# A change to a kernel

A Trainium2 kernel in Tile for eight cores. Each change is traced through the code before it is run; then its result is given, and at the end why.

## The inputs

From the reference program:

~~~python
D_MODEL = 1024
BATCH = 1
SEQ = 256
DEPTH = 4
N_MIXERS = 3
MEM_LEN = 256
EPS = 1e-6
DA_HEADS = 8
DA_QK_DIM = 64
DA_V_DIM = 2 * DA_QK_DIM
Q_BLOCK = 128
REL_BUCKETS = 32
REL_MAX_DIST = 128
HG_EXPAND = 128
HG_HEADS = D_MODEL // HG_EXPAND
HG_V_DIM = D_MODEL // HG_HEADS
HG_CHUNK = 64
SG_CHUNK = 128
SG_GROUPS = 8
SG_WIDTH = D_MODEL
SG_GROUP_DIM = SG_WIDTH // SG_GROUPS
CA_HEADS = 4
CA_HEAD_DIM = D_MODEL // CA_HEADS
D_FF = int(math.ceil(8 * D_MODEL / 3 / 256)) * 256
N_A = (DEPTH + 2) // 3
N_B = (DEPTH + 1) // 3
N_C = DEPTH // 3
kernel_name = "hybrid_diffattn_hgrn2_gmlp_trunk"
_drawn_inputs = setup_float32
def setup_float32(seed: int = 0) -> dict:
    key = jax.random.key(0)
    k = jax.random.split(key, 32)
    f32 = jnp.float32
    def nrm(kk, shape, scale):
        return jax.random.normal(kk, shape, f32) * scale
    def gain(kk, shape):
        return 1.0 + nrm(kk, shape, 0.02)
    D = D_MODEL
    return {
        "x": nrm(k[0], (BATCH, SEQ, D), 1.0),
        "mem": nrm(k[1], (BATCH, MEM_LEN, D), 1.0),
        "rel_bias": nrm(k[2], (DA_HEADS, REL_BUCKETS), 0.5),
        "norm_mix": gain(k[3], (DEPTH, D)),
        "norm_cross": gain(k[4], (DEPTH, D)),
        "norm_ffn": gain(k[5], (DEPTH, D)),
        "norm_mem": gain(k[6], (D,)),
        "norm_final": gain(k[7], (D,)),
        "da_w_in": nrm(k[8], (N_A, D, 3 * D), D ** -0.5),
        "da_w_out": nrm(k[9], (N_A, D, D), D ** -0.5),
        "da_lq1": nrm(k[10], (N_A, DA_QK_DIM), 0.1),
        "da_lk1": nrm(k[11], (N_A, DA_QK_DIM), 0.1),
        "da_lq2": nrm(k[12], (N_A, DA_QK_DIM), 0.1),
        "da_lk2": nrm(k[13], (N_A, DA_QK_DIM), 0.1),
        "da_subln": gain(k[14], (N_A, DA_V_DIM)),
        "hg_w_in": nrm(k[15], (N_B, D, 4 * D), D ** -0.5),
        "hg_w_out": nrm(k[16], (N_B, D, D), D ** -0.5),
        "hg_lower_bounds": nrm(k[17], (DEPTH, HG_HEADS * HG_EXPAND), 0.5),
        "hg_onorm": gain(k[18], (N_B, HG_V_DIM)),
        "sg_w_in": nrm(k[19], (N_C, D, 2 * SG_WIDTH), D ** -0.5),
        "sg_w_out": nrm(k[20], (N_C, SG_WIDTH, D), SG_WIDTH ** -0.5),
        "sg_vnorm": gain(k[21], (N_C, SG_WIDTH)),
        "sg_w_s": nrm(k[22], (N_C, SG_GROUPS, SG_CHUNK, SG_CHUNK), SG_CHUNK ** -0.5),
        "sg_b_s": 1.0 + nrm(k[23], (N_C, SG_GROUPS, SG_CHUNK), 0.1),
        "ca_w_q": nrm(k[24], (DEPTH, D, D), D ** -0.5),
        "ca_w_kv": nrm(k[25], (DEPTH, D, 2 * D), D ** -0.5),
        "ca_w_o": nrm(k[26], (DEPTH, D, D), D ** -0.5),
        "ffn_w_gu": nrm(k[27], (DEPTH, D, 2 * D_FF), D ** -0.5),
        "ffn_w_down": nrm(k[28], (DEPTH, D_FF, D), D_FF ** -0.5),
    }
def setup_float32(seed=0):
    import zlib
    import numpy as np
    out = dict(_drawn_inputs(seed))
    spreads = {}
    factors = {'norm_cross': 8.0,
     'norm_mem': 8.0,
     'norm_final': 2.861,
     'da_subln': 2.945,
     'hg_lower_bounds': 4.333,
     'hg_onorm': 6.032,
     'sg_vnorm': 8.0}
    for name, (base, spread) in spreads.items():
        noise = np.random.default_rng([zlib.crc32(name.encode()), seed]).standard_normal(out[name].shape)
        drawn = base * np.exp(spread * noise) if base else spread * noise
        out[name] = __import__('jax').numpy.asarray(drawn.astype(out[name].dtype))
    for name, factor in factors.items():
        out[name] = (out[name] * factor).astype(out[name].dtype)
    return out
def setup_inputs():
    return {k: jnp.asarray(v).astype(jnp.bfloat16) for k, v in setup_float32(0).items()}
~~~

## The kernel

This version passes the check below. Parts that the changes do not touch are left out, as marked.

~~~python
import math
import numpy as np
import concourse.bass as bass
from concourse import mybir
F32 = mybir.dt.float32
F32R = mybir.dt.float32r
F16 = mybir.dt.float16
BF16 = mybir.dt.bfloat16
ACT = mybir.ActivationFunctionType
ALU = mybir.AluOpType
AX = mybir.AxisListType
NC = 8
# ... lines 13 to 59 left out
    for tt in range(2):
# ... lines 61 to 66 left out
def kernel(tc, ins, outs):
# ... lines 68 to 70 left out
    mm = nc.tensor.matmul
    V_ = nc.vector
    S_ = nc.scalar
    P_ = nc.gpsimd
    with ExitStack() as es:
        cst = es.enter_context(tc.sbuf_pool(name="cst", bufs=1))
        wp = es.enter_context(tc.sbuf_pool(name="wp", bufs=1))
        wk = es.enter_context(tc.sbuf_pool(name="wk", bufs=1))
# ... lines 79 to 82 left out
        def ps(shape=(128, 512), dt=F32):
            cnt[0] += 1
            return pp.tile(list(shape), dt, name=f"ps{cnt[0]}", tag="ps")
# ... lines 86 to 96 left out
        mem_sb = wk.tile([128, 2, 1024], BF16, name="mem_sb", tag="MK")
# ... lines 98 to 107 left out
        P_.dma_start(out=growm[0:32, :], in_=ins["norm_mix"].rearrange("i (c p) -> (i c) p", p=128))
        P_.dma_start(out=growm[32:40, :], in_=ins["norm_mem"].rearrange("(c p) -> c p", p=128))
# ... lines 110 to 114 left out
        def warm(n, after=None):
            p = psf()
            def go():
                for _ in range(n):
                    mm(p[:], lhsT=ones_b[:, 0:128], rhs=ones_b[:], start=True, stop=True)
            if after is None:
                go()
            else:
                with tc.issue_after(after.ins):
                    go()
# ... lines 125 to 138 left out
        for k, nm in enumerate(("da_lq1", "da_lk1", "da_lq2", "da_lk2")):
# ... lines 140 to 145 left out
        for k, nm in ((1, "norm_cross"), (2, "norm_ffn")):
            P_.dma_start(out=grow[k * 32 : (k + 1) * 32, :], in_=ins[nm].rearrange("i (c p) -> (i c) p", p=128))
        P_.dma_start(out=grow[116:118, :], in_=ins["da_subln"][:, :])
        P_.dma_start(out=grow[96:104, :], in_=ins["norm_final"].rearrange("(c p) -> c p", p=128))
        P_.dma_start(out=grow[112:116, :], in_=ins["hg_lower_bounds"][:, :])
        P_.dma_start(out=grow[118:119, :], in_=ins["hg_onorm"][:, :])
        P_.dma_start(out=grow[119:120, :], in_=ins["sg_vnorm"][:, :])
# ... lines 153 to 171 left out
        def cols(dst, src):
            ld(dst, src.rearrange("(c p) n -> p c n", p=128))
        def load_in(src, nk, nm):
            w = wp.tile([128, 8, 512], BF16, name=f"win{nm}", tag="wmix")
            for k in range(nk):
                cols(w[:, :, k * 128 : (k + 1) * 128], src[:, bass.ds(pid * 128 + k * 1024, 128)])
            return w
        def load_full(src, nm, tag):
            w = wp.tile([128, 8, 1024], BF16, name=f"{tag}{nm}", tag="wbig", bufs=3)
            for c in range(0, 8, 2):
                cols(w[:, c : c + 2], src[c * 128 : (c + 2) * 128, :])
            return w
        def load_kv(i):
            w = wp.tile([128, 8, 256], BF16, name=f"wkv{i}", tag="wkv")
            for k in range(2):
# ... lines 187 to 193 stand in the diff
            cols(wd[:, 0:2, :], ins["ffn_w_down"][i, 0:256, :])
            ld(wd[0:96, 2, :], ins["ffn_w_down"][i, 256:352, :])
            return wgu, wd
        mix_src = [("da_w_in", 0, 3), ("hg_w_in", 0, 4), ("sg_w_in", 0, 2), ("da_w_in", 1, 3)]
        mix_out = [("da_w_out", 0), ("hg_w_out", 0), ("sg_w_out", 0), ("da_w_out", 1)]
        def load_win(i):
            nm, j, nk = mix_src[i]
            return load_in(ins[nm][j], nk, f"m{i}")
# ... lines 202 to 211 left out
        wkv = [None] * 4
        wkv[0] = load_kv(0)
# ... lines 214 to 228 left out
        def make_gT():
            pt = psf([128, 128], BF16)
            nc.tensor.transpose(pt[:], grow[:], idb[:])
            V_.tensor_copy(gT[:], pt[:])
# ... lines 233 to 242 left out
        def raw_in(src, gk, H, nm):
            for pc in range(2):
                cs = slice(4 * pc, 4 * pc + 4)
                p = psf([128, 4, 256], BF16)
                for j in range(4):
                    c = 4 * pc + j
                    for a in range(2):
                        nc.tensor.transpose(
                            p[:, j, a * 128 : (a + 1) * 128], src[:, a, c * 128 : (c + 1) * 128], idb[:]
                        )
                t32 = wk.tile([128, 4, 256], F32, name=f"t32{nm}{pc}", tag=("hE", "hAM")[pc])
                for j in range(4):
                    g = gc(gk + 4 * pc + j, 1)
                    if j % 2:
                        S_.activation(t32[:, j], p[:, j], ACT.Copy, scale=g)
                    else:
                        V_.tensor_scalar(t32[:, j], p[:, j], g, None, op0=ALU.mult)
                S_.copy(H[:, 0, cs], t32[:])
                last_v[0] = V_.tensor_tensor(H[:, 1, cs], t32[:], H[:, 0, cs], op=ALU.subtract)
        def raw_rstd(src, nm):
            ss = wk.tile([128, 2], F32, name=f"ss{nm}")
            rc = cst.tile([128, 2], F32, name=f"rcol{nm}")
            for a in range(2):
                junk = wk.tile([128, 1024], BF16, name=f"junk{nm}{a}", tag="junk")
                S_.activation(junk[:], src[:, a], ACT.Square, accum_out=ss[:, a : a + 1])
            rstd_from(rc[:], ss[:], 1024.0)
            R = cst.tile([128, 256], F32, name=f"R{nm}")
            p = psf()
            for a in range(2):
                dg = wk.tile([128, 128], F32, name=f"dg{nm}{a}", tag="dg", bufs=2)
                P_.tensor_scalar(dg[:], idf[:], rc[:, a : a + 1], None, op0=ALU.mult)
                mm(p[:, a * 128 : (a + 1) * 128], lhsT=ones_f[:], rhs=dg[:], start=True, stop=True)
            S_.copy(R[:], p[:, :256])
            return R, rc
        H0 = wk.tile([128, 2, 8, 256], F16, name="H0", tag="H")
        raw_in(x_sb, 0, H0, "x")
        xlast = last_v[0]
        R0, rc0 = raw_rstd(x_sb, "x")
        xres = cst.tile([128, 8, 32], F32, name="xres")
        def own_x():
            p = psf([128, 8, 32], BF16)
# ... lines 284 to 290 stand in the diff
            for pc in range(2):
                cs = slice(4 * pc, 4 * pc + 4)
                g = bc(gc(gk + 4 * pc, 4), 32)
                if hl == 1:
                    V_.tensor_tensor(pay[:, 0, cs], xres[:, cs], g, op=ALU.mult)
                else:
                    V_.tensor_tensor(xg[:, cs], xres[:, cs], g, op=ALU.mult)
                    S_.copy(pay[:, 0, cs], xg[:, cs])
                    V_.tensor_tensor(pay[:, 1, cs], xg[:, cs], pay[:, 0, cs], op=ALU.subtract)
                S_.activation(sq[:, cs], xres[:, cs], ACT.Square)
            r32 = row_rstd(sq, nm)
            H = wk.tile([128, hl, 8, 256], F16, name=f"H{nm}", tag="H")
            R = wk.tile([128, 8, 32], F32, name=f"R{nm}", tag="R256", bufs=2)
            dsts = [
                H[:, h, 4 * pc : 4 * pc + 4].rearrange("p c (r t) -> p c r t", t=32) for pc in range(2) for h in range(hl)
            ]
            srcs = [pay[:, h, 4 * pc : 4 * pc + 4] for pc in range(2) for h in range(hl)]
            n = len(dsts)
            with tc.collective(replica_groups=G8, shared_outs=dsts + [R[:]], sems=n + 1, stream="ag") as cc:
                incs = [
                    cc.remote_dma_broadcast_einops(dsts[k], srcs[k], remote_sem=cc.sems[k], repeat="R p c t -> S p c R t")
                    for k in range(n)
                ]
                ir = cc.remote_dma_broadcast_einops(R[:], r32[:], remote_sem=cc.sems[n], repeat="R p t -> S p R t")
# ... lines 315 to 320 stand in the diff
            for c in range(8):
                mm(p[:, :32], lhsT=ones_b[:, 0:128], rhs=sq[:, c], start=(c == 0), stop=(c == 7))
            r32 = wk.tile([128, 32], F32, name=f"r32{nm}", tag="r32", bufs=2)
# ... lines 324 to 326 left out
        def col_of(R, nm):
            p = psf()
            for a in range(2):
                mm(p[:, a : a + 1], lhsT=R[0:1, a * 128 : (a + 1) * 128], rhs=ones_f[0:1, 0:1], start=True, stop=True)
            c = wk.tile([128, 2], F32, name=f"rcol{nm}", tag="rcol")
            V_.tensor_copy(c[:], p[:, :2])
            return c
        inp = [None]
        def in_proj(p, w, H, hl, pcs=(0, 1), first=True, last=True):
            for pc in pcs:
                for h in range(hl):
                    for c in range(4 * pc, 4 * pc + 4):
                        inp[0] = mm(
                            p,
                            lhsT=w(c),
                            rhs=H[:, h, c, :],
                            start=(c == 0 and h == 0 and first),
                            stop=(c == 7 and h == hl - 1 and last),
                        )
        def in_proj_tok(p, w, H, hl, tt, pcs=(0, 1)):
            for pc in pcs:
                for c in range(4 * pc, 4 * pc + 4):
                    for h in range(hl):
                        inp[0] = mm(
                            p,
                            lhsT=H[:, h, c, tt * 128 : tt * 128 + 128],
                            rhs=w(c),
                            start=(c == 0 and h == 0),
                            stop=(c == 7 and h == hl - 1),
                        )
        def mixer_out(o32, hl, wm, nm, after=None, partial=False, on_split=None):
            if partial:
                hT = wk.tile([128, 256], F16, name=f"so{nm}", tag="so")
                S_.copy(hT[:], o32)
                outp[0] = sum_out([(wm, hT[:])], nm, after, lat=0)
                return
            so = wk.tile([128, 8, hl, 32], F16, name=f"so{nm}", tag="so")
            ov = o32.rearrange("p (s t) -> p s t", t=32)
            x = S_.copy(so[:, :, 0], ov)
            if hl == 2:
                x = V_.tensor_tensor(so[:, :, 1], ov, so[:, :, 0], op=ALU.subtract)
            if on_split:
                on_split(x)
            mo = wk.tile([128, 8, hl, 32], F16, name=f"mo{nm}", tag="mo")
            d = mo[:].rearrange("p r h t -> p r (h t)")
            with tc.collective(replica_groups=G8, shared_outs=[d], sems=1, stream="a2a") as cc:
                inc = cc.remote_dma_broadcast_einops(
                    d, so[:].rearrange("p s h t -> p s (h t)"), remote_sem=cc.sems[0], rearrange="R p S f -> S p R f"
                )
                cc.wait_inc(cc.sems[0], inc, acquire=[d])
            if after:
                with tc.issue_after(cc.last_trigger.ins):
                    after()
            outp[0] = None
            local_proj(wm, [mo[:, :, h] for h in range(hl)])
        outp = [None]
        def local_proj(w, rhs, first=None):
# ... lines 384 to 405 left out
        def head_norm(oT, gain_ap, extra, nm):
            sq = wk.tile([128, 256], F32R, name=f"hsq{nm}", tag="hsq")
            S_.activation(sq[:], oT, ACT.Square)
            p = ps()
            mm(p[:, :256], lhsT=ones_r[:], rhs=sq[:], start=True, stop=True)
            r = wk.tile([128, 256], F32, name=f"hr{nm}", tag="hr")
            rstd_from(r[:], p[:, :256], 128.0)
            o32 = wk.tile([128, 256], F32, name=f"o32{nm}", tag="o32")
            V_.scalar_tensor_tensor(o32[:], oT, gain_ap, r[:], op0=ALU.mult, op1=ALU.mult)
            if extra is not None:
                V_.tensor_tensor(o32[:], o32[:], extra, op=ALU.mult)
# ... lines 417 to 427 stand in the diff
                V_.tensor_tensor(k32[:], p[:, :256], Rm[:], op=ALU.mult)
                S_.copy(pay[:, 0], k32[:])
# ... lines 430 to 436 stand in the diff
                    in_proj_tok(p[:, a * 128 : (a + 1) * 128], lambda c: w[:, c, 128:256], Hm, 2, a)
                    S_.activation(v32[:, a], p[:, a * 128 : (a + 1) * 128], ACT.Copy, scale=rcm[:, a : a + 1])
                vf = v32[:].rearrange("p a d -> p (a d)")
                S_.copy(pay[:, 2], vf)
                if hlv == 2:
                    P_.tensor_tensor(pay[:, 3], vf, pay[:, 2], op=ALU.subtract)
        def kv_send(i, hl, hlv):
            pay = kvst[i]
            KT = wk.tile([128, 2, 8, 256], F16, name=f"KT{i}", tag="KT")
            VV = wk.tile([128, 2, 8, 2, 128], F16, name=f"VV{i}", tag="VV")
            ks = [(KT[:, h], pay[:, h]) for h in range(hl)]
            ks += [(VV[:, h].rearrange("p r a d -> p r (a d)"), pay[:, 2 + h]) for h in range(hlv)]
            with tc.collective(
                replica_groups=G8, shared_outs=[k[0] for k in ks], sems=len(ks), stream="kv"
            ) as cc:
                incs = [
                    cc.remote_dma_broadcast_einops(d, s, remote_sem=cc.sems[k], repeat="R p f -> S p R f")
                    for k, (d, s) in enumerate(ks)
                ]
                for k, (d, s) in enumerate(ks):
                    cc.wait_inc(cc.sems[k], incs[k], acquire=[d])
            KV[i] = (KT, VV)
        kvst = [None] * 4
        KV = [None] * 4
        def ca(i, hx, hl, hlp, hlv):
            KT, VV = KV[i]
            wq, wo = wqs[i], wos[i]
# ... lines 464 to 467 left out
            gk = 32 + i * 8
            pq = ps()
# ... lines 470 to 492 left out
            rb = r32[:].unsqueeze(1).to_broadcast([128, 8, 32])
            pqv = pq[:, :256].rearrange("p (m t) -> p m t", t=32)
            if hl == 1:
                V_.tensor_tensor(qT[:, 0], pqv, rb, op=ALU.mult)
            else:
                q32 = wk.tile([128, 8, 32], F32, name=f"q32{nm}", tag="q32")
                V_.tensor_tensor(q32[:], pqv, rb, op=ALU.mult)
                S_.copy(qT[:, 0], q32[:])
                V_.tensor_tensor(qT[:, 1], q32[:], qT[:, 0], op=ALU.subtract)
            pl = ps()
# ... lines 503 to 509 stand in the diff
                        start=(k == 0),
# ... lines 511 to 516 stand in the diff
            pdt = F32 if hlp == 2 else F16
            P = wk.tile([128, 256], F32, name=f"P{nm}", tag="P")
            S_.activation(P[:], pl[:, :256], ACT.Exp, bias=st[:, 1:2], scale=0.0625, accum_out=st[:, 2:3])
            V_.reciprocal(st[:, 3:4], st[:, 2:3])
            Pn = wk.tile([128, 256], pdt, name=f"Pn{nm}", tag=f"Pn{hlp}")
            V_.tensor_scalar(Pn[:], P[:], st[:, 3:4], None, op0=ALU.mult)
            pt = ps((128, 256), pdt)
# ... lines 524 to 555 left out
        def ffn(i, mid=None, tail=None):
            wgu, wd = wff
            nm = f"f{i}"
            H, R = gather(64 + i * 8, 1, nm)
            with tc.issue_after(last_exp[0].ins):
                S_.preload_act_table_set("silu_and_others")
            if mid:
                mid()
# ... lines 564 to 587 stand in the diff
            rc = wk.tile([128, 2, 8, 4, 32], F16, name=f"rc{nm}", tag="rc")
            po = [ps() for _ in range(4)]
            n = len(parts)
            for ks in [k for k in (range(0, n - lat), range(n - lat, n)) if len(k)]:
                for c2 in range(4):
                    for j in range(2):
                        c = c2 * 2 + j
                        for k in ks:
                            x = mm(
# ... lines 597 to 604 left out
            for c2 in range(4):
# ... lines 606 to 608 left out
                if j == 0:
                    last = S_.copy(dst, iv)
# ... lines 611 to 616 left out
            with tc.collective(replica_groups=G8, shared_outs=dd, sems=2, stream="a2f") as cc:
                incs = [
                    cc.remote_dma_broadcast_einops(
                        dd[pc],
                        src[:, pc].rearrange("p s c t -> p s (c t)"),
                        remote_sem=cc.sems[pc],
# ... lines 623 to 626 left out
                for pc in range(2):
                    cc.wait_inc(cc.sems[pc], incs[pc], acquire=[dd[pc]])
# ... lines 629 to 631 left out
            first = None
            for pc in range(2):
                p = ps()
                for r in range(8):
                    x = mm(p[:, :128], lhsT=id16[:], rhs=dd[pc][:, r], start=(r == 0), stop=(r == 7))
                    first = first or x
# ... lines 638 to 642 left out
        def da(j, H, R, rcol, hl, cdt, fill, on_split=None):
# ... lines 644 to 654 left out
            V = wk.tile([128, 2, 128], cdt, name=f"dV{nm}", tag="dV")
            if rcol is None:
                rcol = col_of(R, nm)
            AT = wk.tile([128, 2, 256], cdt, name=f"AT{nm}", tag="AT")
            pls = {}
            for qt in range(2):
                nk = 128 * (qt + 1)
                for c in range(2):
                    p = pls[qt, c] = ps()
                    mm(p[:, :nk], lhsT=idb[:], rhs=bias_sb[:, qt, :nk], start=True, stop=False)
                    mm(
                        p[:, :nk],
                        lhsT=qk[c * 64 : (c + 1) * 64, 0, qt * 128 : (qt + 1) * 128],
                        rhs=qk[c * 64 : (c + 1) * 64, 1, :nk],
# ... lines 669 to 681 stand in the diff
                st = wk.tile([128, 8], F32, name=f"dst{nm}{qt}", tag="dst", bufs=2)
                for c in range(2):
                    V_.tensor_reduce(st[:, c : c + 1], pls[qt, c][:, :nk], axis=AX.X, op=ALU.max)
                V_.tensor_scalar(st[:, 2:4], st[:, 0:2], -0.125, None, op0=ALU.mult)
                for c in range(2):
                    S_.activation(
                        A[:, c, :nk], pls[qt, c][:, :nk], ACT.Exp, bias=st[:, 2 + c : 3 + c], scale=0.125,
                        accum_out=st[:, 4 + c : 5 + c],
                    )
                V_.reciprocal(st[:, 6:8], st[:, 4:6])
                V_.tensor_tensor(st[:, 7:8], st[:, 7:8], nlam[:, j : j + 1], op=ALU.mult)
                V_.tensor_scalar(A[:, 0, :nk], A[:, 0, :nk], st[:, 6:7], None, op0=ALU.mult)
                V_.scalar_tensor_tensor(
                    A[:, 0, :nk], A[:, 1, :nk], st[:, 7:8], A[:, 0, :nk], op0=ALU.mult, op1=ALU.add
                )
                pt = ps((128, 256), cdt)
                for kt in range(qt + 1):
                    nc.tensor.transpose(
                        pt[:, kt * 128 : (kt + 1) * 128], A[:, 0, kt * 128 : (kt + 1) * 128], (idf if cdt == F32 else id16)[:]
                    )
                S_.copy(
# ... lines 703 to 717 stand in the diff
            S_.activation(lb[:, 1:5], lb[:, 1:5], ACT.Exp, accum_out=lb[:, 5:6])
            V_.reciprocal(lb[:, 6:7], lb[:, 5:6])
            V_.tensor_tensor(lb[:, 7:8], lb[:, 2:3], lb[:, 6:7], op=ALU.mult)
            V_.tensor_scalar(lb[:, 8:9], lb[:, 7:8], -1.0, 1.0, op0=ALU.mult, op1=ALU.add)
            V_.tensor_scalar(lb[:, 9:10], lb[:, 8:9], -1.0, None, op0=ALU.mult)
            V_.tensor_scalar(lb[:, 10:11], lb[:, 7:8], 1e-19, None, op0=ALU.max)
# ... lines 724 to 742 stand in the diff
            lfT = wk.tile([128, 256], F16, name="hlfT")
            V_.tensor_copy(lfT[:], pt[:])
            E = wk.tile([128, 2, 8, 128], F16, name="hE")
            for tt in range(2):
                for hf in range(2):
                    p = ps()
                    mm(
                        p[:],
                        lhsT=lfT[:, tt * 128 : (tt + 1) * 128],
                        rhs=hsum[:, tt, 4 * hf : 4 * hf + 4, :].rearrange("p l t -> p (l t)"),
                        start=True,
                        stop=True,
                    )
# ... lines 756 to 764 stand in the diff
                sl = slice(tt * 128, (tt + 1) * 128)
                for M_, s_ in ((MK, key), (MQ, q)):
# ... lines 767 to 786 stand in the diff
                for hf in range(2):
                    p = ps()
                    for k in range(4):
                        l = hf * 4 + k
                        if l < 7:
                            mm(p[:, k * 128 : (k + 1) * 128], lhsT=MK[:, tt, l], rhs=MQ[:, tt, l], start=True, stop=True)
                        else:
                            mm(p[:, k * 128 : (k + 1) * 128], lhsT=key[:, sl], rhs=q[:, sl], start=True, stop=True)
# ... lines 795 to 801 left out
            mm(pc[:, :128], lhsT=MK[:, 0, 7], rhs=MQ[:, 1, 7], start=True, stop=True)
            ax = wk.tile([128, 128], F16, name="hax")
            S_.copy(ax[:], pc[:, :128])
            po = ps()
            for tt in range(2):
                lst = [(V[:, h, tt], AM[:, tt, l]) for l in range(8) for h in range(2)]
                if tt == 1:
                    lst += [(V[:, h, 0], ax[:]) for h in range(2)]
                for k, (a, b) in enumerate(lst):
# ... lines 811 to 819 stand in the diff
            vt = wk.tile([128, 2, 128], F32, name="svt", tag="htq")
            vs = wk.tile([128, 2, 2], F32, name="svs")
            junk = wk.tile([128, 128], F32, name="sjunk")
# ... lines 823 to 830 stand in the diff
            vr = wk.tile([128, 8, 2], F32, name="svr")
            with tc.collective(replica_groups=G8, shared_outs=[vr[:]], sems=1, stream="sv") as cc:
                inc = cc.remote_dma_broadcast_einops(vr[:], vs[:, 0, :], remote_sem=cc.sems[0], repeat="R p f -> S p R f")
                cc.wait_inc(cc.sems[0], inc, acquire=[vr[:]])
            pu = ps()
            in_proj(pu[:, :256], lambda c: w[:, c, 0:128], H, 1)
            uT = wk.tile([128, 256], F32, name="suT", tag="htg")
            V_.tensor_tensor(uT[:], pu[:, :256], R, op=ALU.mult)
# ... lines 839 to 846 stand in the diff
            p = ps()
            for tt in range(2):
                V_.tensor_scalar(vn[:, tt, :], vt[:, tt, :], vs[:, 1, tt : tt + 1], None, op0=ALU.mult)
                mm(p[:, tt * 128 : (tt + 1) * 128], lhsT=vn[:, tt, :], rhs=wsT[:], start=True, stop=True)
            V_.scalar_tensor_tensor(
                h32[:].rearrange("p (a t) -> p a t", a=2),
                p[:, :256].rearrange("p (a t) -> p a t", a=2),
                gT[:, 119:120],
                bsb[:].unsqueeze(1).to_broadcast([128, 2, 128]),
                op0=ALU.mult,
# ... lines 857 to 863 stand in the diff
        subg = cst.tile([128, 2], F32, name="subg")
        def make_lam():
            for k in range(2):
                V_.tensor_tensor(lpr[:, k], lq[:, 2 * k], lq[:, 2 * k + 1], op=ALU.mult)
            V_.tensor_reduce(lsum[:], lpr[:], axis=AX.X, op=ALU.add)
            S_.activation(lsum[:], lsum[:], ACT.Exp)
            V_.tensor_tensor(nlam[:], lsum[:, 1, :], lsum[:, 0, :], op=ALU.subtract)
            for j, li in ((0, 0), (1, 3)):
                init = 0.8 - 0.6 * math.exp(-0.3 * li)
                V_.tensor_scalar(nlam[:, j : j + 1], nlam[:, j : j + 1], -init, None, op0=ALU.add)
                V_.tensor_scalar(subg[:, j : j + 1], gT[:, 116 + j : 117 + j], 1.0 - init, None, op0=ALU.mult)
        Hm = cst.tile([128, 2, 8, 256], F16, name="Hm")
        hk = [2, 2, 2, 1]
# ... lines 877 to 897 stand in the diff
        ws_sb = cst.tile([128, 128], BF16, name="ws_sb")
        tri = cst.tile([128, 128], BF16, name="tri")
        bsb = cst.tile([128, 128], BF16, name="bsb")
        wsT = cst.tile([128, 128], F16, name="wsT")
# ... lines 902 to 906 left out
        nc.sync.dma_start(out=ws_sb[:], in_=ins["sg_w_s"][0, 0])
        nc.sync.dma_start(out=tri[:], in_=tri_d[:, :])
        nc.sync.dma_start(out=bsb[:], in_=ins["sg_b_s"][0, 0].partition_broadcast(128))
        wqs = [None] * 5
# ... lines 911 to 922 stand in the diff
        def get_ff(i):
            nonlocal wff
# ... lines 925 to 966 stand in the diff
                    V_.tensor_tensor(wsT[:], pw[:], tri[:], op=ALU.mult)
            ffn(i, None, tail)
        sq = wk.tile([128, 8, 32], BF16, name="sqfin", tag="sqg")
        xg = wk.tile([128, 8, 32], F32, name="xgfin", tag="xg")
        for pc in range(2):
            cs = slice(4 * pc, 4 * pc + 4)
            V_.tensor_tensor(xg[:, cs], xres[:, cs], bc(gT[:, 96 + 4 * pc : 100 + 4 * pc], 32), op=ALU.mult)
# ... lines 974 to 995 left out
        with tc.collective(replica_groups=G8, shared_outs=[fin[:]], sems=1, stream="ag") as cc:
            inc = cc.remote_dma_broadcast_einops(fin[:], ob[:], remote_sem=cc.sems[0], repeat="R p f -> S p R f")
            cc.wait_inc(cc.sems[0], inc, acquire=[fin[:]])
# ... lines 999 to 1004 left out
~~~

## The check

Each version is built for the chip and then run in the instruction-level simulator with its race detector on. The run must end, and the outputs must be finite and agree with the reference within bounds. A version can fail by a data race, a semaphore race, a deadlock, NaN or inf, wrong values, a read of memory that it has not written, or a refusal by the build. The simulator fills memory that was never written with NaN and refuses most reads of bytes that still belong to an earlier tile. Tile gives a tile its slot at its first write; tiles of one tag take their slots in the order in which the code first writes them, while other ready work may be reordered; a deadlock over slots is found when the kernel is built.

## Change 1, to the kernel above

~~~diff
--- before.py
+++ after.py
@@ -187,7 +187,8 @@
                 cols(w[:, :, k * 128 : (k + 1) * 128], ins["ca_w_kv"][i, :, bass.ds(pid * 128 + k * 1024, 128)])
             return w
         def load_ffn(i):
-            wgu = wp.tile([128, 8, 704], BF16, name=f"wgu{i}", tag="wgu")
+            wgu = wp.tile([128, 8, 736], BF16, name=f"wgu{i}", tag="wgu")
+            P_.memset(wgu[:, :, 704:736], 0.0)
             for k in range(2):
                 cols(wgu[:, :, k * 352 : (k + 1) * 352], ins["ffn_w_gu"][i, :, bass.ds(pid * 352 + k * 2816, 352)])
             wd = wp.tile([128, 3, 1024], BF16, name=f"wd{i}", tag="wd")
@@ -284,7 +285,7 @@
             for c in range(8):
                 nc.tensor.transpose(p[:, c, :], xo_sb[:, c * 128 : (c + 1) * 128], idb[0:32, 0:32])
             V_.tensor_copy(xres[:], p[:])
-        def gather(gk, hl, nm):
+        def gather(gk, hl, nm, then=None):
             pay = wk.tile([128, hl, 8, 32], F16, name=f"pay{nm}", tag="pay", bufs=2)
             sq = wk.tile([128, 8, 32], BF16, name=f"sq{nm}", tag="sqg")
             xg = wk.tile([128, 8, 32], F32, name=f"xg{nm}", tag="xg") if hl == 2 else None
@@ -315,6 +316,9 @@
                 for k in range(n):
                     cc.wait_inc(cc.sems[k], incs[k], acquire=[dsts[k]])
                 cc.wait_inc(cc.sems[n], ir, acquire=[R[:]])
+            if then:
+                with tc.issue_after(cc.last_trigger.ins):
+                    then()
             return H, R[:].rearrange("p r t -> p (r t)")
         def row_rstd(sq, nm):
             p = psf()
@@ -417,11 +421,14 @@
             return o32
         def passes(hl):
             return [(0, 0), (0, 1), (1, 0)] if hl == 2 else [(0, 0)]
+        def kv_pay(i):
+            if kvst[i] is None:
+                kvst[i] = wk.tile([128, 4, 256], F16, name=f"kvp{i}", tag="kvp")
+            return kvst[i]
         def kv_make(i, hl, hlv, part):
             w = wkv[i]
             if part == 0:
-                pay = wk.tile([128, 4, 256], F16, name=f"kvp{i}", tag="kvp")
-                kvst[i] = pay
+                pay = kv_pay(i)
                 k32 = wk.tile([128, 256], F32, name=f"k32{i}", tag="k32")
                 p = psf()
                 in_proj(p[:, :256], lambda c: w[:, c, 0:128], Hm, 2)
@@ -430,7 +437,7 @@
                 if hl == 2:
                     P_.tensor_tensor(pay[:, 1], k32[:], pay[:, 0], op=ALU.subtract)
             else:
-                pay = kvst[i]
+                pay = kv_pay(i)
                 v32 = wk.tile([128, 2, 128], F32, name=f"v32{i}", tag="v32")
                 p = psf()
                 for a in range(2):
@@ -503,7 +510,7 @@
             lst = [(h1, h2, b) for (h1, h2) in passes(hl) for b in range(2)]
             for h in range(4):
                 for k, (h1, h2, b) in enumerate(lst):
-                    mm(
+                    x = mm(
                         pl[32 * h : 32 * h + 32, :256],
                         lhsT=qT[:, h1, 2 * h + b, :],
                         rhs=KT[:, h2, 2 * h + b, :],
@@ -511,6 +518,10 @@
                         stop=(k == len(lst) - 1),
                         tile_position=(0, 32 * h),
                     )
+            if 0 < i < 3:
+                kv_make(i + 1, hk[i + 1], hv[i + 1], 1)
+            else:
+                warm(4, x)
             st = wk.tile([128, 4], F32, name=f"st{nm}", tag="st")
             V_.tensor_reduce(st[:, 0:1], pl[:, :256], axis=AX.X, op=ALU.max)
             V_.tensor_scalar(st[:, 1:2], st[:, 0:1], -0.0625, None, op0=ALU.mult)
@@ -564,24 +575,30 @@
             hT = wk.tile([128, 3, 256], F16, name=f"hT{nm}", tag="hT")
             ms = [128, 128, 96]
             pg = [ps() for _ in range(3)]
+            acc = {}
+            for k in range(6):
+                u, b = k // 3, k % 3
+                acc[u, b] = pg[k // 2][:, (k % 2) * 256 : (k % 2) * 256 + 256]
             for pc in range(2):
                 for u in range(2):
                     for b in range(3):
                         o = u * 352 + b * 128
-                        in_proj(pg[b][: ms[b], u * 256 : (u + 1) * 256], lambda c: wgu[:, c, o : o + ms[b]], H, 1, (pc,), u == 0, u == 1)
+                        k = u * 3 + b
+                        in_proj(acc[u, b], lambda c: wgu[:, c, o : o + 128], H, 1, (pc,), k % 2 == 0, k % 2 == 1)
                         if pc == 0 and u == 0 and b == 0:
                             in_ffn(i, inp[0])
-            sl = []
-            for b in range(3):
-                m = ms[b]
-                t = wk.tile([128, 256], F32, name=f"sl{nm}{b}", tag="sl", bufs=3)
-                V_.tensor_tensor(t[:m], pg[b][:m, :256], R[:m], op=ALU.mult)
-                last = S_.activation(t[:m], t[:m], ACT.Silu)
-                V_.tensor_tensor(t[:m], t[:m], R[:m], op=ALU.mult)
-                sl.append(t)
-            for b in range(3):
-                m = ms[b]
-                V_.tensor_tensor(hT[:m, b], sl[b][:m], pg[b][:m, 256:], op=ALU.mult)
+            sl = wk.tile([128, 3, 256], F32, name=f"sl{nm}", tag="sl")
+            for bs in ((0, 1), (2,)):
+                v = sl[:, bs[0] : bs[-1] + 1]
+                n = len(bs)
+                Rb = R.unsqueeze(1).to_broadcast([128, n, 256])
+                V_.tensor_tensor(
+                    v, pg[0][:].rearrange("p (a t) -> p a t", a=2) if n == 2 else acc[0, 2].unsqueeze(1), Rb, op=ALU.mult
+                )
+                S_.activation(v, v, ACT.Silu)
+                V_.tensor_tensor(v, v, Rb, op=ALU.mult)
+            V_.tensor_tensor(hT[:, 0], sl[:, 0], acc[1, 0], op=ALU.mult)
+            V_.tensor_tensor(hT[:, 1:3], sl[:, 1:3], pg[2][:].rearrange("p (a t) -> p a t", a=2), op=ALU.mult)
             sum_out([(wd[: ms[k], k], hT[: ms[k], k]) for k in range(3)], nm, tail, silu=True)
         def sum_out(parts, nm, tail=None, silu=False, lat=1):
             src = wk.tile([128, 2, 8, 4, 32], F16, name=f"src{nm}", tag="src")
@@ -669,13 +686,13 @@
                         start=False,
                         stop=True,
                     )
-            fill[0]()
+            if fill:
+                fill[2]()
             pv = psf()
             for tt in range(2):
                 in_proj_tok(pv[:, tt * 128 : (tt + 1) * 128], lambda c: w[:, c, 256:384], H, hl, tt)
             for tt in range(2):
                 S_.activation(V[:, tt, :], pv[:, tt * 128 : (tt + 1) * 128], ACT.Copy, scale=rcol[:, tt : tt + 1])
-            fill[1]()
             for qt in range(2):
                 nk = 128 * (qt + 1)
                 A = wk.tile([128, 2, 256], cdt, name=f"A{nm}{qt}", tag="A", bufs=2)
@@ -703,15 +720,17 @@
                     AT[:, 0 : qt + 1, qt * 128 : (qt + 1) * 128],
                     pt[:, : (qt + 1) * 128].rearrange("p (k t) -> p k t", t=128),
                 )
+            if fill:
+                fill[0]()
             po = ps()
             mm(po[:, 0:128], lhsT=V[:, 0, :], rhs=AT[:, 0, 0:128], start=True, stop=True)
             mm(po[:, 128:256], lhsT=V[:, 0, :], rhs=AT[:, 0, 128:256], start=True, stop=False)
             mm(po[:, 128:256], lhsT=V[:, 1, :], rhs=AT[:, 1, 128:256], start=False, stop=True)
             o32 = head_norm(po[:, :256], subg[:, j : j + 1], None, nm)
-            mixer_out(o32[:], hl, wmo, nm, fill[2], j == 1, on_split)
-        def hg(fill):
+            mixer_out(o32[:], hl, wmo, nm, fill and fill[1], j == 1, on_split)
+        def hg():
             w = win
-            H, R = gather(8, 2, "hg")
+            H, R = gather(8, 2, "hg", lambda: kv_send(1, hk[1], hv[1]))
             lb = wk.tile([128, 12], F32, name="lb")
             V_.tensor_reduce(lb[:, 0:1], gT[:, 112:116], axis=AX.X, op=ALU.max)
             V_.tensor_scalar(lb[:, 1:5], gT[:, 112:116], lb[:, 0:1], None, op0=ALU.subtract)
@@ -724,19 +743,33 @@
             def proj(o, nm):
                 p = ps()
                 in_proj(p[:, :256], lambda c: w[:, c, o : o + 128], H, 2)
+                return p
+            def sig(p, nm):
                 t = wk.tile([128, 256], F32, name=f"ht{nm}", tag=f"ht{nm}")
                 V_.tensor_tensor(t[:], p[:, :256], R, op=ALU.mult)
                 e = wk.tile([128, 256], F32, name=f"he{nm}", tag=f"he{nm}")
                 S_.activation(e[:], t[:], ACT.Exp, scale=-1.0)
-                V_.tensor_scalar(e[:], e[:], 1.0, None, op0=ALU.add)
-                V_.reciprocal(e[:], e[:])
+                V_.tensor_scalar(e[:], e[:], 1e30, 1.0, op0=ALU.min, op1=ALU.add)
+                S_.activation(e[:], e[:], ACT.Ln)
+                S_.activation(e[:], e[:], ACT.Exp, scale=-1.0)
                 return t, e
-            _, sf = proj(128, "f")
+            pf_ = proj(128, "f")
             in_mixer(1, inp[0])
+            _, sf = sig(pf_, "f")
             lf = wk.tile([128, 256], F16, name="hlf")
             S_.activation(lf[:], sf[:], ACT.Ln, bias=lb[:, 10:11], scale=lb[:, 8:9])
             key = wk.tile([128, 256], F16, name="hkey")
             V_.tensor_scalar(key[:], sf[:], lb[:, 9:10], lb[:, 8:9], op0=ALU.mult, op1=ALU.add)
+            pq = proj(0, "q")
+            tq, sq_ = sig(pq, "q")
+            q = wk.tile([128, 256], F16, name="hq")
+            V_.tensor_tensor(q[:], sq_[:], tq[:], op=ALU.mult)
+            rcol = col_of(R, "hg")
+            V = wk.tile([128, 2, 2, 128], F16, name="hV")
+            v32 = wk.tile([128, 2, 128], F32, name="hv32")
+            pv = ps()
+            for tt in range(2):
+                in_proj_tok(pv[:, tt * 128 : (tt + 1) * 128], lambda c: w[:, c, 256:384], H, 2, tt)
             pt = ps((128, 256), F16)
             for tt in range(2):
                 nc.tensor.transpose(pt[:, tt * 128 : (tt + 1) * 128], lf[:, tt * 128 : (tt + 1) * 128], id16[:])
@@ -756,9 +789,6 @@
                     S_.activation(
                         E[:, tt, 4 * hf : 4 * hf + 4, :].rearrange("p l t -> p (l t)"), p[:], ACT.Exp
                     )
-            tq, sq_ = proj(0, "q")
-            q = wk.tile([128, 256], F16, name="hq")
-            V_.tensor_tensor(q[:], sq_[:], tq[:], op=ALU.mult)
             MQ = wk.tile([128, 2, 8, 128], F16, name="MQ")
             MK = wk.tile([128, 2, 8, 128], F16, name="MK")
             for tt in range(2):
@@ -767,20 +797,14 @@
                     V_.tensor_tensor(
                         M_[:, tt], E[:, tt], s_[:, sl].unsqueeze(1).to_broadcast([128, 8, 128]), op=ALU.mult
                     )
-            rcol = col_of(R, "hg")
-            V = wk.tile([128, 2, 2, 128], F16, name="hV")
-            v32 = wk.tile([128, 2, 128], F32, name="hv32")
-            pv = ps()
-            for tt in range(2):
-                in_proj_tok(pv[:, tt * 128 : (tt + 1) * 128], lambda c: w[:, c, 256:384], H, 2, tt)
+            for tt in range(2):
                 S_.activation(v32[:, tt, :], pv[:, tt * 128 : (tt + 1) * 128], ACT.Copy, scale=rcol[:, tt : tt + 1])
             P_.tensor_copy(V[:, 0], v32[:])
             P_.tensor_tensor(V[:, 1], v32[:], V[:, 0], op=ALU.subtract)
-            tg, sg_ = proj(384, "g")
+            pg_ = proj(384, "g")
+            tg, sg_ = sig(pg_, "g")
             gate = wk.tile([128, 256], F32, name="hgate")
             P_.tensor_tensor(gate[:], sg_[:], tg[:], op=ALU.mult)
-            fill[1]()
-            fill[2]()
             AM = wk.tile([128, 2, 8, 128], F16, name="hAM")
             for tt in range(2):
                 sl = slice(tt * 128, (tt + 1) * 128)
@@ -811,9 +835,9 @@
                     mm(po[:, tt * 128 : (tt + 1) * 128], lhsT=a, rhs=b, start=(k == 0), stop=(k == len(lst) - 1))
             o32 = head_norm(po[:, :256], gT[:, 118:119], gate[:], "hg")
             mixer_out(o32[:], 2, wmo, "hg")
-        def sg(fill):
+        def sg():
             w = win
-            H, R = gather(16, 1, "sg")
+            H, R = gather(16, 1, "sg", lambda: kv_send(2, hk[2], hv[2]))
             with tc.issue_after(last_exp[0].ins):
                 S_.preload_act_table_set("gelu_and_others")
             rcol = col_of(R, "sg")
@@ -823,8 +847,6 @@
             pv = ps()
             for tt in range(2):
                 in_proj_tok(pv[:, tt * 128 : (tt + 1) * 128], lambda c: w[:, c, 128:256], H, 1, tt)
-                if tt == 0:
-                    in_mixer(2, inp[0])
             for tt in range(2):
                 S_.activation(vt[:, tt, :], pv[:, tt * 128 : (tt + 1) * 128], ACT.Gelu, scale=rcol[:, tt : tt + 1])
                 S_.activation(junk[:], vt[:, tt, :], ACT.Square, accum_out=vs[:, 0, tt : tt + 1])
@@ -839,8 +861,8 @@
             last = S_.activation(uT[:], uT[:], ACT.Gelu)
             with tc.issue_after(last.ins):
                 S_.preload_act_table_set("natural_log_exp_and_others")
-            fill[1]()
-            V_.tensor_reduce(vs[:, 1, :], vr[:].rearrange("p r a -> p a r"), axis=AX.X, op=ALU.add)
+            x = V_.tensor_reduce(vs[:, 1, :], vr[:].rearrange("p r a -> p a r"), axis=AX.X, op=ALU.add)
+            in_mixer(2, x)
             rstd_from(vs[:, 1, :], vs[:, 1, :], 1024.0)
             vn = wk.tile([128, 2, 128], F16, name="svn")
             h32 = wk.tile([128, 256], F32, name="sh32", tag="heq")
@@ -857,7 +879,7 @@
                 op1=ALU.add,
             )
             V_.tensor_tensor(h32[:], h32[:], uT[:], op=ALU.mult)
-            mixer_out(h32[:], 1, wmo, "sg", fill[2], True)
+            mixer_out(h32[:], 1, wmo, "sg", None, True)
         lpr = wk.tile([128, 2, 2, 64], F32, name="lpr", tag="hef")
         lsum = cst.tile([128, 2, 2], F32, name="lsum")
         nlam = cst.tile([128, 2], F32, name="nlam")
@@ -877,21 +899,20 @@
         hv = [2, 1, 1, 1]
         hx = [2, 2, 1, 1]
         Rm = rcm = wff = None
-        def fill_for(i):
-            def first():
-                if i == 0:
-                    with tc.issue_after(inp[0].ins), tc.issue_after(xlast.ins):
-                        raw_in(mem_sb, 104, Hm, "mm")
-                        make_gT()
-                        own_x()
-                        make_lam()
-            def make():
-                nonlocal Rm, rcm
-                if i == 0:
-                    Rm, rcm = raw_rstd(mem_sb, "mm")
-                kv_make(i, hk[i], hv[i], 0)
-                kv_make(i, hk[i], hv[i], 1)
-            return first, make, lambda: kv_send(i, hk[i], hv[i])
+        def first():
+            with tc.issue_after(inp[0].ins), tc.issue_after(xlast.ins):
+                raw_in(mem_sb, 104, Hm, "mm")
+                own_x()
+        def first_lam():
+            with tc.issue_after(inp[0].ins), tc.issue_after(xlast.ins):
+                make_gT()
+                make_lam()
+        def first_kv():
+            nonlocal Rm, rcm
+            Rm, rcm = raw_rstd(mem_sb, "mm")
+            kv_make(0, hk[0], hv[0], 0)
+            kv_make(0, hk[0], hv[0], 1)
+            kv_send(0, hk[0], hv[0])
         wmo = load_wmo(0)
         hmask = cst.tile([128, 8, 128], BF16, name="hmask")
         hsum = cst.tile([128, 2, 8, 128], F16, name="hsum")
@@ -911,12 +932,19 @@
         wos = [None] * 5
         def get_q(i):
             wqs[i] = load_full(ins["ca_w_q"][i], f"{i}", "wq")
+        def get_q_part(i, h):
+            if h == 0:
+                wqs[i] = wp.tile([128, 8, 1024], BF16, name=f"wq{i}", tag="wbig", bufs=3)
+            for c in range(4 * h, 4 * h + 4, 2):
+                cols(wqs[i][:, c : c + 2], ins["ca_w_q"][i, c * 128 : (c + 2) * 128, :])
         def get_o(i):
             wos[i] = load_full(ins["ca_w_o"][i], f"{i}", "wo")
         def held(inst, *fns):
             for f in fns:
                 _, dl = grab(f)
                 hold(dl, inst)
+        def get_kv(i):
+            wkv[i] = load_kv(i)
         def get_mo(i):
             nonlocal wmo
             wmo = load_wmo(i)
@@ -925,42 +953,47 @@
             wff = load_ffn(i)
         def get_in(i):
             nonlocal win
-            wkv[i] = load_kv(i)
             win = load_win(i)
         def in_mixer(i, inst):
             if i == 1:
-                held(inst, lambda: get_mo(1), lambda: get_q(1))
+                held(inst, lambda: get_mo(1), lambda: get_q(1), lambda: get_kv(2))
             elif i == 2:
-                held(inst, lambda: get_mo(2), lambda: get_o(2))
+                held(inst, lambda: get_mo(2), lambda: get_o(2), lambda: get_kv(3))
             elif i == 3:
                 held(inst, lambda: get_mo(3), lambda: get_o(3))
         def in_cross1(i, inst):
             if i == 0:
-                held(inst, lambda: get_o(0))
+                held(inst, lambda: get_o(0), lambda: get_kv(1))
             elif i == 1:
                 held(inst, lambda: get_o(1))
             held(inst, lambda: get_ff(i))
-            if i == 1:
-                held(inst, lambda: get_q(2))
         def in_cross2(i, inst):
             if i == 2:
-                held(inst, lambda: get_q(3))
+                held(inst, lambda: get_q_part(3, 0))
         def in_ffn(i, inst):
             if i < 3:
                 held(inst, lambda: get_in(i + 1))
+            if i == 1:
+                held(inst, lambda: get_q(2))
+            if i == 2:
+                held(inst, lambda: get_q_part(3, 1))
         for i in range(4):
             if i == 0:
-                da(0, H0, R0[:], rc0, 2, F32, fill_for(0), lambda x: held(x, lambda: get_q(0)))
+                da(0, H0, R0[:], rc0, 2, F32, (first, first_kv, first_lam), lambda x: held(x, lambda: get_q(0)))
             elif i == 1:
-                hg(fill_for(1))
+                hg()
             elif i == 2:
-                sg(fill_for(2))
+                sg()
             elif i == 3:
-                H3, R3 = gather(24, 1, "d3")
-                da(1, H3, R3, None, 1, F16, fill_for(3))
+                H3, R3 = gather(24, 1, "d3", lambda: kv_send(3, hk[3], hv[3]))
+                da(1, H3, R3, None, 1, F16, None)
             in_cross1(i, outp[0])
             ca(i, hx[i], hk[i], hv[i], hv[i])
             def tail(i=i):
+                if i < 3:
+                    kv_make(i + 1, hk[i + 1], hv[i + 1], 0)
+                if i == 0:
+                    kv_make(1, hk[1], hv[1], 1)
                 if i == 0:
                     pw = psf([128, 128], BF16)
                     nc.tensor.transpose(pw[:], ws_sb[:], idb[:])
~~~

### Trace

1. Hunks in order.
 - `load_ffn`: `wgu` widens from 704 to 736 columns; a GpSimd memset covers 704:736.
 - `gather`: new `then`, run under `issue_after(cc.last_trigger.ins)`.
 - `kv_pay`: tag `kvp` payload is made by whichever half comes first.
 - `ca`: after the logits, `kv_make(i+1, …, 1)` for i = 1, 2, else `warm(4, x)`.
 - `ffn`: six accumulators over three banks, 128 rows each, joined elementwise work, one `sl` tile.
 - `da`: fills reordered, None allowed.
 - `hg`: fills gone, `proj` split from `sig`, reciprocal becomes Ln and Exp, some work moved earlier.
 - `sg`: fills gone, `in_mixer(2, x)` hangs on a VectorE instruction.
 - Tail: `first`, `first_lam`, `first_kv`, `get_q_part`, `get_kv`, new places for loads and sends.

2. PSUM flags in `ffn`. `acc`: (0,0) and (0,1) are the halves of `pg[0]`, (0,2) and (1,0) of `pg[1]`, (1,1) and (1,2) of `pg[2]`. With pc = 0, k = 0 begins with `start` at c = 0; k = 1 has `first` False. Does k = 1 add to stale data? The Trainium skill's PSUM page says that `first_mm` clears the bits of the whole bank over the written quadrants, and a matmul without it overwrites where the bit is clear. The k = 0 output covers all 128 partitions, so columns 256:512 are clear and k = 1 overwrites. Then k = 2 starts bank 1 and k = 4 bank 2. In pc = 1, c starts at 4, so no start recurs and each half adds. Eight chunks per accumulator; the pairing holds.

3. Weight columns. `o = u * 352 + b * 128`, always 128 wide. u=0, b=2 reads 256:384, of which 352:384 are up-projection columns: written data. u=1, b=2 reads 608:736, of which 704:736 come from `P_.memset(wgu[:, :, 704:736], 0.0)`. Rows 96:128 of slice 2 therefore hold silu(finite) × 0. `sum_out([(wd[: ms[k], k], hT[: ms[k], k])` takes only 96 rows of it. Neither an unwritten read nor a wrong sum arises.

4. Could the memset race or block? It is now the first write of the tile, so it takes the slot. `get_ff(i)` runs in `in_cross1(i)`, after `ffn(i-1)` was emitted, so the previous readers stand earlier and Tile orders the memset after their release. Its bytes are disjoint from the two DMAs at 0:352 and 352:704. `grab` and `hold` are not printed; whether the memset is also held is unseen, but unheld it has only the slot and queue order to obey. Growth is 8·32·2 = 512 bytes per partition; the space total cannot be formed.

5. Elementwise operands in `ffn`. The bs = (0,1) call reads `pg[0]` as [128,2,256] with `Rb` from SBUF; bs = (2,) reads `acc[0, 2].unsqueeze(1)`, [128,1,256], against `sl[:, 2:3]`. Then `hT[:, 0]` reads `acc[1, 0]`, and `hT[:, 1:3]` reads `pg[2]`, which holds (1,1) and (1,2). The order matches b = 1, 2. Each VectorE instruction has at most one PSUM input, as the PSUM page requires. All of `sl` is written before it is read. The `po` tiles reuse slots only after these reads, none of which depends on `po`.

6. Key/value life cycle, by layer.
 - Layer 0: `first_kv` sets `Rm, rcm`, makes both halves and sends. It runs as `fill[1]` in `mixer_out`, after `first` wrote `Hm`.
 - Layer 1: weights from `get_kv(1)` in `in_cross1(0)`; both halves in `tail(0)`; sent in `gather(8…)`.
 - Layer 2: `get_kv(2)` in `in_mixer(1)`; part 1 in `ca(1)`, part 0 in `tail(1)`; sent in `gather(16…)`.
 - Layer 3: `get_kv(3)` in `in_mixer(2)`; part 1 in `ca(2)`, part 0 in `tail(2)`; sent in `gather(24…)`.
 Does a single `wkv` slot close a cycle? Load 2 waits for both readers of weights 1, in `tail(0)`, already emitted; load 3 waits for `tail(1)`. No load precedes a reader it must await.

7. Payload slots. `kvp2` is first written in `ca(1)`, after `kv_send(1)`; `kvp3` in `ca(2)`, after `kv_send(2)`. With hk[2] = 2, hv[2] = 1, planes 0, 1, 2 are written and exactly those sent; for layer 3, planes 0 and 2. Both halves look up `kvst[i]`, so they share one tile. The first write being part 1 rather than part 0 changes nothing in that lookup.

8. `KT`/`VV` reuse. `kv_send(1)` writes what `ca(0)` read. `shared_outs` declares those destinations, and `ca(0)` is complete in program order before `hg`. The `wait_inc(…, acquire=[d])` lines remain in `kv_send`. Layers 2 and 3 repeat this after `ca(1)` and `ca(2)`. The send sits behind the gather's triggers by `issue_after`, an order already used by `mixer_out`; every core emits the same sequence.

9. The `da(0)` reorder. Does anything read `nlam`, `subg`, `xres` or `Hm` too soon? `fill[2]()` is `first_lam`, before the softmax that uses `nlam[:, j : j + 1]`; `make_gT` precedes `make_lam`, which reads `gT`. `first` runs before `po`; its `raw_in` uses gain index 104, and `gc` is not printed, but the old order called that `raw_in` before `make_gT`, and now `make_gT` comes first. `own_x` precedes `ca(0)`. `mem_sb` has tag `MK`; its last reader, `raw_rstd` in `first_kv`, comes before `hg` writes `MK`. For da(1), `fill and fill[1]` is None, and `sum_out` has `tail=None` as its default.

10. `wbig` with three slots. First-write order is now wmo0, q0, o0, wmo1, q1, o1, q2, o2, q3, o3. q2 moves to `in_ffn(1)` and takes wmo1's slot; o2 takes q1's after `ca(1)`; q3 takes o1's; o3 takes q2's after `ca(2)`. `get_q_part(3, 0)` writes chunks 0:4, and `get_q_part(3, 1)` chunks 4:8 in `in_ffn(2)`, before `ca(3)`. No other `wbig` write falls between the halves. The call to `in_cross2` is not printed; it must lie in the left-out lines of `ca`.

11. `hg` arithmetic. e = exp(-t), then min with 1e30 and add 1, then exp(-ln(·)) = 1/(1+exp(-t)). Exp and Ln share one table set by the ScalarE page; that page gives exp an error near 165 ULP, about 2e-5, small beside F16. `pv` stays live across `pt` and the four hsum tiles; its readers wait on nothing that follows them, and `pf_` and `pq` are released by `sig`. `q`, `V`, `v32` and `rcol` are each still written before use.

12. `sg` and `ca` additions. `x = V_.tensor_reduce` precedes `in_mixer(2, x)`, and `get_mo(2)` still comes before `mixer_out` reads `wmo`. In `ca`, `x` is bound by the logit loop; `kv_make` uses `psf`, not the `pl` bank. `hold` taking a VectorE instruction cannot be judged beyond its unseen body.

13. Forecast. No traced order, slot or flag fails. The riskiest new access is the 128-wide read of `wgu[:, :, 704:736]`, closed by the memset in `load_ffn` and by the 96-row cut in `sum_out`. Residual doubt lies in `grab`/`hold` with that memset and in SBUF space. The version is expected to pass.

Verdict before the run: it passes the check (chance of passing: 80 in 100).

### Result

The version passed the check.

## Why change 1 passed

A near version read memory that it had not written, or went out of bounds:

~~~text
concourse.bass_interp.WorkerFailure: Worker process crashed during simulation: 1 (exit code 1), 2 (exit code 1), 3 (exit code 1), 4 (exit code 1), 5 (exit code 1), 6 (exit code 1), 7 (exit code 1), 8 (exit code 1)
Worker 1 raised RuntimeError: Attempt to read data for sbuf tensor nlam_246 (id: 41) accessed memory that's uninitialized
(The other workers' errors are in this exception's `raised`, and on stderr.)
~~~

From that version to this one (the hunks that bear on the fault; 12 others are left out):

~~~diff
--- before.py
+++ after.py
@@ -686,4 +687,6 @@
                         stop=True,
                     )
+            if fill:
+                fill[2]()
             pv = psf()
             for tt in range(2):
@@ -894,6 +903,8 @@
             with tc.issue_after(inp[0].ins), tc.issue_after(xlast.ins):
                 raw_in(mem_sb, 104, Hm, "mm")
+                own_x()
+        def first_lam():
+            with tc.issue_after(inp[0].ins), tc.issue_after(xlast.ins):
                 make_gT()
-                own_x()
                 make_lam()
         def first_kv():
@@ -952,16 +968,17 @@
                 held(inst, lambda: get_o(1))
             held(inst, lambda: get_ff(i))
-            if i == 1:
-                held(inst, lambda: get_q(2))
         def in_cross2(i, inst):
-            pass
+            if i == 2:
+                held(inst, lambda: get_q_part(3, 0))
         def in_ffn(i, inst):
             if i < 3:
                 held(inst, lambda: get_in(i + 1))
             if i == 1:
-                held(inst, lambda: get_o(2))
+                held(inst, lambda: get_q(2))
+            if i == 2:
+                held(inst, lambda: get_q_part(3, 1))
         for i in range(4):
             if i == 0:
-                da(0, H0, R0[:], rc0, 2, F32, (first, first_kv), lambda x: held(x, lambda: get_q(0)))
+                da(0, H0, R0[:], rc0, 2, F32, (first, first_kv, first_lam), lambda x: held(x, lambda: get_q(0)))
             elif i == 1:
                 hg()
~~~

The easiest place to break was the reordered `da(0)`. The softmax loop reads `nlam[:, j : j + 1]`. The change moves `fill[0]()` to after that loop, just before `po`, so whatever produces `nlam` cannot stay inside `first`.

The version keeps this right with `if fill:` / `fill[2]()` ahead of the `pv` projection. `fill[2]` is `first_lam`, which calls `make_gT()` and then `make_lam()`. `nlam` and `subg` are therefore written, in program order, before the loop and before `head_norm(po[:, :256], subg[:, j : j + 1], None, nm)`.

The near version shows what this prevents. Its tuple was `(first, first_kv)`, with `make_gT` and `make_lam` still inside `first`, and it had no call before the loop. The read was emitted ahead of every write, and the message names `nlam_246` as uninitialized; the reading instruction is not named, but is likely the `V_.tensor_tensor` on `st[:, 7:8]`. Tile derives dependencies from accesses in the order in which the code makes them, so a later write is no producer for an earlier read. The check's text gives the rule that a read of unwritten memory fails.

The other new read of possibly unwritten bytes, `wgu` columns 704:736, is covered by the memset.

On a chip. No chip run of this version is shown, and a pass in the simulator leaves that open.

The trace in hindsight. Step 9 decided it: `first_lam` stands "before the softmax that uses `nlam[:, j : j + 1]`", with `make_gT` ahead of `make_lam`. Step 13 ranked the `wgu` read as riskiest, while the near run failed on `nlam`; step 9 had already closed that. Steps 4, 10 and 12 lean on the unprinted `grab`, `hold`, `psf` and the `in_cross2` call. Step 9 on `gc` and step 8 on `issue_after` lean partly on what the old code did. In the check, the pass settles the doubts about the memset, SBUF space and a VectorE instruction as a hold point.

To carry over. When a deferred block of setup moves later in a Tile kernel, list every tile it writes and check that each first read still comes after the write in emission order; split the block where one does not.
